# A change to a kernel

A Trainium2 kernel in raw Bass. Each change is traced through the code before it is run; then its result is given, and at the end why.

## The inputs

From the reference program:

~~~python
D_MODEL = 1024
BATCH = 1
SEQ = 1024
DEPTH = 1
DEC_BATCH = 1
DEC_SEQ = 512
PAST_LEN = 128
MIX_WIDTH = D_MODEL
HEAD_DIM = 64
D_FOURIER = MIX_WIDTH // 2
D_LRU = MIX_WIDTH - D_FOURIER
N_FOURIER_HEADS = D_FOURIER // HEAD_DIM
N_LRU_HEADS = D_LRU // HEAD_DIM
D_IN = D_FOURIER + 2 * D_LRU
CONV_WIDTH = 4
CONV_PAD_LEFT = 2
CONV_PAD_RIGHT = CONV_WIDTH - 1 - CONV_PAD_LEFT
LRU_C = 8.0
D_FF = 4 * D_MODEL
N_MOD = 6
EPS = 1e-6
kernel_name = "hybrid_fnet_rglru_adaln_encoder"
_drawn_inputs = setup_inputs
def setup_inputs(seed: int = 0) -> dict:
    key = jax.random.key(seed)
    ks = jax.random.split(key, 24)
    f32 = jnp.float32
    nrm = lambda k, shape, scale: (jax.random.normal(k, shape, f32) * scale).astype(f32)
    a0 = jax.random.uniform(ks[18], (DEPTH, 2, D_LRU), f32, 0.9, 0.999)
    return {
        "x_prompt": nrm(ks[0], (BATCH, SEQ, D_MODEL), 1.0),
        "x_sample": nrm(ks[1], (DEC_BATCH, DEC_SEQ, D_MODEL), 1.0),
        "c_prompt": nrm(ks[2], (BATCH, D_MODEL), 1.0),
        "c_sample": nrm(ks[3], (DEC_BATCH, D_MODEL), 1.0),
        "g_mix": 1.0 + nrm(ks[4], (DEPTH, D_MODEL), 0.02),
        "g_mlp": 1.0 + nrm(ks[5], (DEPTH, D_MODEL), 0.02),
        "w_mod": nrm(ks[6], (DEPTH, D_MODEL, N_MOD * D_MODEL), 0.5 * D_MODEL ** -0.5),
        "b_mod": nrm(ks[7], (DEPTH, N_MOD * D_MODEL), 0.02),
        "w_in": nrm(ks[8], (DEPTH, D_MODEL, D_IN), D_MODEL ** -0.5),
        "w_fourier": nrm(ks[9], (DEPTH, N_FOURIER_HEADS, HEAD_DIM, HEAD_DIM), HEAD_DIM ** -0.5),
        "conv_w": nrm(ks[10], (DEPTH, CONV_WIDTH, D_LRU), 0.5),
        "conv_b": nrm(ks[11], (DEPTH, D_LRU), 0.02),
        "w_rgate": nrm(ks[12], (DEPTH, 2, N_LRU_HEADS, HEAD_DIM, HEAD_DIM), HEAD_DIM ** -0.5),
        "b_rgate": nrm(ks[13], (DEPTH, 2, N_LRU_HEADS, HEAD_DIM), 0.02),
        "w_igate": nrm(ks[14], (DEPTH, 2, N_LRU_HEADS, HEAD_DIM, HEAD_DIM), HEAD_DIM ** -0.5),
        "b_igate": nrm(ks[15], (DEPTH, 2, N_LRU_HEADS, HEAD_DIM), 0.02),
        "lru_lambda": jnp.log(a0) - jnp.log1p(-a0),
        "w_out": nrm(ks[16], (DEPTH, MIX_WIDTH, D_MODEL), MIX_WIDTH ** -0.5),
        "w_ff1": nrm(ks[17], (DEPTH, D_MODEL, D_FF), D_MODEL ** -0.5),
        "w_ff2": nrm(ks[19], (DEPTH, D_FF, D_MODEL), D_FF ** -0.5),
        "g_final": 1.0 + nrm(ks[20], (D_MODEL,), 0.02),
    }
def setup_inputs(seed=0):
    import zlib
    import numpy as np
    out = dict(_drawn_inputs(seed))
    spreads = {}
    factors = {'g_mix': 8.0,
     'g_mlp': 18.057,
     'conv_b': 3.863,
     'b_rgate': 23.038,
     'b_igate': 8.0,
     'g_final': 8.049}
    for name, (base, spread) in spreads.items():
        noise = np.random.default_rng([zlib.crc32(name.encode()), seed]).standard_normal(out[name].shape)
        drawn = base * np.exp(spread * noise) if base else spread * noise
        out[name] = __import__('jax').numpy.asarray(drawn.astype(out[name].dtype))
    for name, factor in factors.items():
        out[name] = (out[name] * factor).astype(out[name].dtype)
    return out
~~~

## The kernel

This version passes the check below. Parts that the changes do not touch are left out, as marked.

~~~python
from contextlib import ExitStack
import numpy as np
import concourse.bass as bass
from concourse import mybir
F32 = mybir.dt.float32
F32R = mybir.dt.float32r
ALU = mybir.AluOpType
ACT = mybir.ActivationFunctionType
AX = mybir.AxisListType
P = 128
CH = 512
SEQS = (1024, 512)
OFFS = (0, 1024)
T = sum(SEQS)
NCH = T // CH
SEQ_OF = (0, 0, 1)
D = 1024
KD = D // P
DF = 512
FT = DF // P
# ... lines 21 to 30 left out
QC = CH // 2
HTOK = T // 2
NPAIR = NB // 2
GF = 4
REST = 4
JOBS = [(0, 0, CH)] + [(p, 0, HTOK) for p in range(1, NPAIR)]
JOBS.insert(REST + 1, (0, CH, HTOK))
NJ = len(JOBS)
A11, A12, A21, A22 = range(4)
P1, P5, P6, P2, P7, P3, P4 = range(7)
U2, C11, B11, C22, B22, C12, B12, T1, T3, T2, T4 = range(1, 12)
HI_ORDER = ((P1, P2, P3, P5, P6, P7, P4), (P1, P5, P6, P2, P3, P7, P4))
S_B11, S_T2, S_T3, S_T4, S_B21, S_T1, S_B22 = range(7)
# ... lines 44 to 46 left out
W2_PARTS = ((A11,), (A21, A22, A11), (A11, A21), (A22,), (A12,), (SUM1,), (A12, SUM2))
# ... lines 48 to 52 left out
NPOOL, NSMALL = 3, 2
SUM_AT = ({P5: 1, P6: 2, P7: 3, P4: 4}, {P5: 1, P6: 2, P4: 3, P7: 4})
BANKS = (((0, 0, CH),), ((0, CH, QC), (1, CH, QC)), ((1, 0, CH),), ((2, 0, CH),), ((2, CH, QC), (3, CH, QC)),
# ... lines 56 to 61 left out
UPAD = (0, PADL + SEQS[0] + PADR)
# ... lines 63 to 71 left out
V_GMLP = V_GMIX + KD
V_GFIN = V_GMLP + KD
V_CONVW = V_GFIN + KD
# ... lines 75 to 78 left out
NV = V_LAM + 2 * FT
SHIFT1, SCALE1, GATE1, SHIFT2, SCALE2, GATE2 = range(NMOD)
def build_encoder(nc, vec_d, xT_d, w_mod_d, w_mod1_d, w_in_d, w_gate_d, w_four_d, w_out_d, w_ff1_d, w_ff2_d,
# ... lines 82 to 87 left out
    def place(name, shape, dtype, offset):
        at[name] = offset
        return nc.alloc_sbuf_tensor_at(name, shape, dtype, offset=offset)
# ... lines 91 to 95 left out
    vec = fixed("vec", [P, NV])
# ... lines 97 to 111 left out
    QT = 4 * T
# ... lines 113 to 124 left out
    rr = place("rr", [P, T], F32, X0)
    ii = place("ii", [P, T], F32, X0 + QT)
    aa = place("aa", [P, T], F32, X0 + 2 * QT)
    qq = place("qq", [P, T], F32, X0 + 3 * QT)
    uc_at = (X0 + 4 * QT,) * (FT - 1) + (W0 + HALF + (4 * UPADW + 511) // 512 * 512,)
    uc = [place(f"uc{f}", [P, T], F32, o) for f, o in enumerate(uc_at)]
    hf = place("hf", [P, T], F32, X0 + 5 * QT)
    uc_hi = place("uc_hi", [P, T], F32R, X0 + 6 * QT)
    uc_lo = place("uc_lo", [P, T], F32R, X0 + 7 * QT)
    yr = place("yr", [P, FT, T], F32, W0)
# ... lines 135 to 137 left out
    sp = place("sp", [P, 6, 2 * FT], F32, e0 + 64)
# ... lines 139 to 169 left out
    u_f = [place("u_f0", [P, T], F32, s0 + 10240), place("u_f1", [P, T], F32, W0 + HALF),
           place("u_f2", [P, T], F32, X0 + 6 * QT), place("u_f3", [P, T], F32, X0 + 7 * QT)]
    HT = T // 2
# ... lines 173 to 233 left out
    t4b_s, t4b_lo, t4b_hi = (place(n, [P, FT, QC], dt, t4_at + 16384 + o) for n, dt, o in (
        ("t4b_s", F32, 0), ("t4b_lo", F32R, 0), ("t4b_hi", F32R, 4096)))
    def token_operand(i, part):
# ... lines 237 to 241 left out
        a, b = slice(0, QC), slice(QC, CH)
# ... lines 243 to 249 left out
    def hi_count(i, part):
        return 7 * part + HI_ORDER[part].index(i) + 1
    w1_raw = [place(f"w1_raw{b}", [P, FT * P], F32, W0 + 2048 * b) for b in range(4)]
    w1_hi = [place(f"w1_hi{i}", [P, FT * P], F32R, W0 + 8192 + 4096 * i) for i in range(4)]
    w1_lo = [place(f"w1_lo{i}", [P, FT * P], F32R, W0 + 10240 + 4096 * i) for i in range(4)]
# ... lines 255 to 260 stand in the diff
        return hid[S_T4] if j == S_B11 and q else hid[j]
    hid = [place(f"hid{j}", [P, HTOK], F32, hid_at + 3072 * o) for j, o in enumerate((0, 5, 1, 6, 3, 4, 2))]
    assert t4_at + 24576 <= W0 + 49152 and hid_at + 7 * 3072 <= nc.sbuf_usable_end
    w2_raw = [place(f"w2_raw{i}", [P, GF, CH], F32, A0 + o) for i, o in enumerate((
        0, 16384, 40960, 65536, 8192, 122880))]
    w2_hi = [place(f"w2_hi{i}", [P, GF, CH], F32R, A0 + o) for i, o in enumerate((24576, 32768))]
    w2_lo = [place(f"w2_lo{i}", [P, GF, CH], F32R, A0 + o) for i, o in enumerate((49152, 57344))]
    hin_at = (A0 + 98304, A0 + 73728, A0 + 110592)
    hin = [place(f"hin{i}", [P, GF, HTOK], F32, o) for i, o in enumerate(hin_at)]
    hin_lo = [place(f"hin_lo{i}", [P, GF, HTOK], F32R, o) for i, o in enumerate(hin_at)]
    hin_hi = [place(f"hin_hi{i}", [P, GF, HTOK], F32R, o) for i, o in enumerate((
        A0 + 131072, A0 + 86016, hid_at))]
    x2 = place("x2", [P, KD, T], F32, W0)
    fin_acc = place("fin_acc", [P, HTOK], F32, hid_at + 12288)
    fin_sq = [place(f"fin_sq{i}", [P, HTOK], F32, hid_at + 12288 + 3072 * (i + 1)) for i in range(2)]
    fin_b = place("fin_b", [P, 4, QC], F32, hin_at[1])
    fin_r = place("fin_r", [P, CH], F32, hin_at[1] + 4096)
    fin_s = place("fin_s", [P, QC], F32, hin_at[1] + 6144)
    fin_diag = place("fin_diag", [P, HTOK], F32, hid_at + 12288 + 9216)
    assert hid_at + 24576 <= nc.sbuf_usable_end
    x_mid = nc.dram_tensor("x_mid", (P, NCH, KD, CH), F32, kind="Internal").ap()
    hid_d = nc.dram_tensor("hid_all", (7, P, NPAIR, HTOK), F32, kind="Internal").ap()
    sum_d = nc.dram_tensor("w2_sums", (2, P, NPAIR, CH), F32, kind="Internal").ap()
    ps = ctx.enter_context(nc.psum_tensor("bank", [P, 8 * CH], F32))
    bank = [ps[:, i * CH:(i + 1) * CH] for i in range(8)]
    GB, MB, NBK = (4, 5, 7), 6, 7
# ... lines 287 to 346 left out
    op_sum = sem("op_sum")
    op_hi = sem("op_hi")
    op_lo = [sem(f"op_lo{i}") for i in range(7)]
    ld_w1 = [sem(f"ld_w1_{b}") for b in range(4)]
    st_x = [sem(f"st_x{c}") for c in range(NCH)]
    w1_sum, w1_hi_done, w1_lo_done = sem("w1_sum"), sem("w1_hi_done"), sem("w1_lo_done")
# ... lines 353 to 366 left out
    small_sqd = sem("small_sqd")
    last_evac, small_r = sem("last_evac"), sem("small_r")
    scaled, y_done_p = sem("scaled"), sem("y_done_p")
    y_done = sem("y_done")
# ... lines 371 to 420 left out
    def _(sp):
        sp.dma_start(vec[:], vec_d).then_inc(ld_vec, 16)
        def load_first(q):
            src = w_mod1_d[q].rearrange("p (i k n) -> p i k n", i=2, k=KD)
            parts = len(ld_first[q])
            for h in range(parts):
                ks = slice(h * KD // parts, (h + 1) * KD // parts)
                for i in range(2):
                    sp.dma_start(mod_first[q][:, i, ks, :], src[:, i, ks, :]).then_inc(ld_first[q][h], 16)
# ... lines 430 to 489 left out
        def spill(i):
            c = ORDER[i]
            sp.wait_ge(out_evac, (i + 1) * KD)
            sp.dma_start(x_mid[:, c], x[:, c]).then_inc(st_x[c], 16)
        def load_w1(q, blocks):
            pair = JOBS[q][0]
# ... lines 496 to 502 stand in the diff
                sp.wait_ge(hid_step, NHID * q + step)
                if q == 0 and step in (B11, B22):
                    sp.wait_ge(first_relu, 2 if step == B11 else 6)
            else:
                sp.wait_ge(ff1_sq, q + 1)
            sp.dma_start(hid_d[j, :, pair, c0:c1], hid_tile(j, q)[:, c0:c1]).then_inc(st_hid[j], 16)
# ... lines 509 to 521 left out
        def load_w2(n):
            j, g = divmod(n, GF)
            for at, b in enumerate(W2_PARTS[j]):
                m = first_load(n) + at
                if m < RAWS:
                    sp.wait_ge(ff1_mm, 7 * (NJ - 1) + (P1, P7, P7, P3, P7, P6)[m] + 1)
                else:
                    w2_freed(m - RAWS)
                if b < SUM1:
                    tiles = slice((b % 2) * NPAIR + GF * g, (b % 2) * NPAIR + GF * (g + 1))
                    src = w_ff2_d[tiles, :, (b // 2) * CH:(b // 2 + 1) * CH].rearrange("t p n -> p t n")
                else:
                    sp.wait_ge(st_sum[b - SUM1][g], 16)
                    src = sum_d[b - SUM1, :, GF * g:GF * (g + 1)]
                sp.dma_start(w2_raw[m % RAWS][:], src).then_inc(ld_w2[m % RAWS], 16)
        def load_hin(n):
            j, g = divmod(n, GF)
            if n < 3:
                sp.wait_ge(ff1_mm, 7 * (NJ - 1) + (P5, P3, P6)[n] + 1)
# ... lines 541 to 552 left out
                sp.dma_start(sum_d[i, :, GF * g:GF * (g + 1)], w2_raw[m % RAWS][:]).then_inc(st_sum[i][g], 16)
        spill(0)
        spill(1)
        sp.wait_ge(out_mm, 2 * KD + 2)
        load_w1(0, (A11, A21, A22, A12))
        spill(2)
# ... lines 559 to 577 stand in the diff
            if q + 1 == NJ:
                load_w2(1)
            store_hid(q, S_B22, B22)
            if q + 1 == NJ:
                load_hin(1)
            store_hid(q, S_T1, T1)
            store_hid(q, S_T3, T3)
            store_hid(q, S_T2, T2)
        store_hid(NJ - 1, S_B21, 0)
        store_hid(NJ - 1, S_T4, T4)
        load_step(2)
        sp.wait_ge(ff1_mm, 7 * NJ)
        for dst, src in ((x2[:, :, 0:CH], x_mid[:, 0]), (x2[:, :, CH:HTOK], x_mid[:, 1, :, 0:QC]),
                         (x2[:, :, HTOK:HTOK + CH], x_mid[:, 2]), (x2[:, :, HTOK + CH:T], x_mid[:, 1, :, QC:CH])):
            sp.dma_start(dst, src).then_inc(ld_xmid, 16)
# ... lines 593 to 598 left out
        for q in range(4):
            sp.wait_ge(y_done, 2 * q + 2)
            sp.dma_start(rows_of(q, 0, HTOK), x2[:, 2 * q:2 * q + 2, 0:HTOK]).then_inc(st_y[q], 16)
        def store_big(d, e):
            rows = yT_d[d * P:e * P, 2 * CH:T].rearrange("(k p) n -> p k n", p=P)
            sp.dma_start(rows, x2[:, d:e, HTOK:HTOK + CH]).then_inc(st_big, 16)
        sp.wait_ge(y_done_p, 1)
        store_big(5, 6)
        sp.wait_ge(y_done, KD + 2)
        store_big(0, 2)
        sp.wait_ge(y_done_p, 3)
        store_big(6, 8)
        sp.wait_ge(y_done, KD + 4)
# ... lines 612 to 622 stand in the diff
            sp.wait_ge(st_y[q], 32)
    @block.tensor
    def _(pe):
        def three(out, w_hi, w_lo, v_hi, v_lo, first, last):
            pe.matmul(out, w_lo, v_hi, start=first, stop=False)
            pe.matmul(out, w_hi, v_lo, start=False, stop=False)
# ... lines 629 to 642 left out
        def norm_spread(n):
            pe.wait_ge(rc_done, n + 1)
            for b in range(4):
                m = pe.matmul(norm_bank(n)[:, b * P:(b + 1) * P], rc[:, b:b + 1].to_broadcast([P, P]), ident[:],
# ... lines 647 to 859 left out
        def ff1_product(q, i):
            o = 7 * q + i
            own = 2 * (q % 2)
            buf = {P1: own, P6: own, P7: own, P4: own, P5: 1, P2: 2 - own, P3: 3}[i] * 2 * CH
            pe.wait_ge(w1_lo_done, o + 1)
            if q == 0:
                pe.wait_ge(out_evac, 2 * KD + (5 if i == P1 else 7))
# ... lines 867 to 869 left out
            if i == P1:
# ... lines 871 to 873 left out
            elif i == P2:
                after(pe, ff1_copy, 4 * q)
            elif i == P3:
                after(pe, hid_step, NHID * (q - 1) + C12)
            else:
                pe.wait_ge(ff1_copy, 4 * q + {P6: 1, P7: 2, P4: 3}[i])
            _, c0, c1 = JOBS[q]
            parts = [part for part in range(2) if c0 <= CH * part < c1]
            for part in parts:
# ... lines 883 to 885 left out
                out = ps[:, buf + CH * part:buf + (CH, HTOK)[part]]
                for kk in range(FT):
                    w = slice(kk * P, (kk + 1) * P)
                    m = three_more(out, w1_hi[o % 4][:, w], w1_lo[o % 4][:, w], v_hi[:, kk], v_lo[:, kk],
                                   i in (P1, P5, P2, P3) and kk == 0, kk == FT - 1)
            m.then_inc(ff1_mm, 1)
        for q in range(NJ):
            for i in range(7):
# ... lines 894 to 896 left out
                elif q == 0 and i == P6:
# ... lines 898 to 903 left out
        def fin_spread(h):
            pe.wait_ge(rstd_done, h + 1)
            for b in range(6):
                m = pe.matmul(ps[:, 6 * CH + b * P:6 * CH + (b + 1) * P], rc_half[:, b:b + 1].to_broadcast([P, P]),
# ... lines 908 to 955 left out
        pe.wait_ge(y_done, KD)
# ... lines 957 to 963 left out
        for i in range(4):
            pe.wait_ge(small_sqd, i + 1)
# ... lines 966 to 970 left out
        for k in (7, 3):
            for b in range(2):
                m = pe.matmul(bank[k][:, b * P:(b + 1) * P], rc_half[:, b:b + 1].to_broadcast([P, P]), ident[:],
# ... lines 974 to 976 left out
    def _(act):
# ... lines 978 to 996 left out
        def root(n):
            act.wait_ge(norm_mm, n + 1)
            after(act, rc_done, n)
            act.activation(sd[:], norm_bank(n)[:, 0:4], ACT.Sqrt, bias=eps[:], scale=1.0 / D
# ... lines 1001 to 1019 left out
        act.activation(c_sig[:], vec[:, V_C:V_C + 2 * KD], ACT.Sigmoid).then_inc(vec_act, 1)
        act.wait_ge(vec_dve, 1)
        act.activation(sp[:, 1, :], sp[:, 0, :], ACT.Exp, scale=-1.0).then_inc(vec_act, 1)
# ... lines 1023 to 1028 left out
        def front_hi(c, q):
            s = SEQ_OF[c]
            for k in (2 * q, 2 * q + 1):
                act.wait_ge(xn_done, scaled_count(c, k))
                act.activation(hi(c, k), x[:, c, k, :], ACT.Identity, bias=mod[:, SHIFT1, k, s:s + 1]
# ... lines 1034 to 1071 left out
        def evac_in(j):
            for c in range(NCH):
                n = NCH * j + c
                act.wait_ge(in_mm, in_order(n))
                src = in_bank(n)[:]
                cols = slice(c * CH, (c + 1) * CH)
                if j < 2 * FT and j % 2 == 0:
# ... lines 1079 to 1081 left out
                    act.activation(u_pad[:, o:o + CH], src, ACT.Copy).then_inc(in_evac, 1)
                elif j < 2 * FT:
                    act.activation(yr[:, j // 2, cols], src, ACT.Gelu_apprx_tanh).then_inc(in_evac, 1)
                else:
# ... lines 1086 to 1092 left out
                    act.activation(u_f[f][:, cols], src, ACT.Copy).then_inc(in_evac, 1)
# ... lines 1094 to 1111 left out
        def gate_sigmoids(g, gate):
# ... lines 1113 to 1117 left out
            for c in range(NCH):
                act.wait_ge(gate_mm, (2 * g + gate) * NCH + c + 1)
                b = vec[:, col + d * FT + f:col + d * FT + f + 1]
                act.activation(dst[:, c * CH:(c + 1) * CH], bank[GB[c]][:], ACT.Sigmoid, bias=b
                               ).then_inc(gate_sig, 1)
        def lru_coefficients(g):
# ... lines 1124 to 1128 left out
            act.activation(aa[:], rr[:], ACT.Exp, scale=decay[:, 0, w:w + 1]).then_inc(lru_a, 1)
            act.wait_ge(lru_a, g + 1)
            act.activation(rr[:], rr[:], ACT.Tanh, scale=decay[:, 1, w:w + 1]).then_inc(lru_t, 1)
# ... lines 1132 to 1144 left out
        def table_hi():
            act.wait_ge(ld_tab, 32)
            act.wait_ge(ld_sin, 32)
            for i in range(6):
                src, hi_part, _ = table_parts(i)
                act.activation(hi_part, src, ACT.Copy).then_inc(tab_hi_done, 1)
# ... lines 1151 to 1177 left out
        def pq_split_hi(f):
# ... lines 1179 to 1183 left out
            for i in range(3):
                act.wait_ge(pq_mm, 3 * f + i + 1)
                act.activation(pq_hi[b][:, i, :], bank[PQ_BANKS[f][i]][:], ACT.Copy,
                               scale=SEQS[0 if i < 2 else 1] ** -0.5).then_inc(pq_hi_done, 1)
        def edge_out():
            act.wait_ge(edge_mm, 1)
            src = bank[NBK][:, 0:2 * FT].rearrange("p (f e) -> p f e", e=2)
            for s in range(2):
                for sign in range(2):
                    m = act.activation(bias_e[:, :, s, sign], src[:, :, s], ACT.Copy,
                                       scale=SEQS[s] ** -0.5 * (1 - 2 * sign))
            m.then_inc(bias_done, 1)
        def copy_e(f):
            act.wait_ge(bias_done, 1)
            even, odd = (bank[i] for i in EO_BANKS[f % 2])
            for s in range(2):
                act.wait_ge(eo_mm, 2 * f + s + 1)
                after(act, eo_done, 2 * (f - 1) + 1 + s)
                src = bank[5] if s else even
                for sign in range(2):
                    act.activation(e_even[s][:, sign::2], src[:, sign:NE:2], ACT.Identity,
# ... lines 1205 to 1208 left out
                act.activation(edges, src[:, 0:NE:QS], ACT.Identity, bias=bias_e[:, f, s, 0:1]).then_inc(e_done, 1)
# ... lines 1210 to 1242 left out
        def modulate(n, tiles=range(KD)):
            c = chunk_of(n)
            s = SEQ_OF[c]
            for k in tiles:
                m = n * KD + k
                act.wait_ge(xn_done, xn_count(n) + k + 1)
                act.activation((h2_f, h2_r)[k // FT][:, c, k % FT, :], n_t[k % 2][:], ACT.Identity,
                               bias=mod[:, SHIFT2, k, s:s + 1]).then_inc(hhi_done, 1)
        def token_hi(i, part):
            v, v_hi, _ = token_operand(i, part)
            if i in (P1, P2, P3):
                act.wait_ge(hhi_done, (2 * NN if part else NN + (2 if i == P3 else 1)) * KD)
            else:
                act.wait_ge(op_sum, 4 * part + SUM_AT[part][i])
            act.activation(v_hi, v, ACT.Copy).then_inc(op_hi, 1)
        def split_w1_hi(q, i):
            o = 7 * q + i
            if o < 4:
                act.wait_ge(out_mm, 2 * KD + 3)
            else:
                act.wait_ge(ff1_mm, o - 3)
# ... lines 1264 to 1270 stand in the diff
            act.activation(w1_hi[o % 4][:], src[:], ACT.Copy).then_inc(w1_hi_done, 1)
        def ff1_out(q, i, j, step):
            _, c0, c1 = JOBS[q]
            buf = 2 * (q % 2) * 2 * CH
            act.wait_ge(ff1_mm, 7 * q + i + 1)
            if q > 1 or i != P1:
                after(act, hid_step, NHID * (q - 1) + step)
                after(act, st_hid[j], 16 * q)
            act.activation(hid_tile(j, q)[:, c0:c1], ps[:, buf + c0:buf + c1], ACT.Relu if i == P4 else ACT.Copy
                           ).then_inc(ff1_copy, 1)
            if i == P4:
# ... lines 1282 to 1289 left out
        for n in range(NN, 2 * NN):
# ... lines 1291 to 1295 left out
            for k in range(1, KD):
                if n == NN + 1 and k == 3:
                    token_hi(P1, 0)
                    token_hi(P2, 0)
                elif n == NN + 2 and k == 2:
                    token_hi(P3, 0)
                    split_w1_hi(0, P1)
                    token_hi(P5, 0)
                elif n == NN + 2 and k == 3:
                    token_hi(P6, 0)
                elif n == NN + 2 and k == 4:
                    token_hi(P7, 0)
                    split_w1_hi(0, P5)
                elif n == NN + 2 and k == 5:
                    split_w1_hi(0, P6)
                    split_w1_hi(0, P2)
                elif n == NN + 2 and k == 6:
                    token_hi(P4, 0)
                square(n, k)
        def split_w2_hi(n):
            m = first_load(n)
            if n < 2:
                act.wait_ge(ff1_mm, 7 * (NJ - 1) + (P1, P7)[n] + 1)
# ... lines 1319 to 1326 left out
        def split_hin_hi(n):
            act.wait_ge(ld_hin[n % 3], 16 * (n // 3 + 1))
            if n < 2:
                act.wait_ge(ff1_mm, 7 * (NJ - 1) + (P6, P3)[n] + 1)
# ... lines 1331 to 1336 left out
        def fin_square(h, e):
# ... lines 1338 to 1346 left out
            size = CH if h and e > 3 else HTOK
            act.activation((fin_acc if e == 0 else fin_sq[e % 2])[:, 0:size], x2[:, d, h * HTOK:h * HTOK + size],
                           ACT.Square).then_inc(fin_sqd, 1)
        def small_square(u, i):
            d = DD[2 * u] + i
            if u == 1 and i == 0:
                act.wait_ge(last_evac, 1)
# ... lines 1354 to 1359 stand in the diff
            act.activation(sd_half[:], bank[6][:, 0:6], ACT.Sqrt, bias=eps[:], scale=1.0 / D).then_inc(sd_done, 1)
        ff1_out(0, P1, S_B11, T1)
        split_w1_hi(0, P7)
        root(2 * NN - 1)
        split_w1_hi(0, P3)
        ff1_out(0, P6, S_T3, T2)
        split_w1_hi(0, P4)
        modulate(2 * NN - 1, range(4))
        split_w1_hi(1, P1)
        ff1_out(0, P7, S_B22, T2)
        modulate(2 * NN - 1, range(4, KD))
        token_hi(P1, 1)
        split_w1_hi(1, P5)
        token_hi(P5, 1)
        split_w1_hi(1, P6)
        first_relu_square(S_B11, B11, 1)
        first_relu_square(S_T3, B12, 3)
        ff1_out(0, P4, S_B21, T4)
        for q in range(1, NJ):
            ff1_out(q, P1, S_B11, T1)
            if q == 1:
                token_hi(P6, 1)
                split_w1_hi(1, P2)
                first_relu_square(S_B22, B22, 5)
# ... lines 1384 to 1392 stand in the diff
                split_w1_hi(q, P3)
                ff1_out(q, P6, S_T3, T2)
            split_w1_hi(q, P4)
            if q in (1, REST + 1):
                ff1_out(q, P7, S_B22, T2)
            if q + 1 < NJ:
                split_w1_hi(q + 1, P1)
# ... lines 1400 to 1402 left out
            if q not in (1, REST + 1):
                ff1_out(q, P7, S_B22, T2)
            if q + 1 < NJ:
                split_w1_hi(q + 1, P5)
                split_w1_hi(q + 1, P6)
            if q == REST:
                split_w1_hi(q + 1, P2)
            ff1_out(q, P4, S_B21, T4)
            if q + 1 < NJ and q != REST:
                split_w1_hi(q + 1, P2)
        for n in range(NSTEP):
# ... lines 1414 to 1421 left out
            elif n == 25:
                split_hin_hi(n + 2)
                for e in range(3):
                    fin_square(1, e)
                split_w2_hi(n + 2)
                fin_square(1, 3)
                for d in range(KD - NPOOL, KD):
# ... lines 1429 to 1437 stand in the diff
        act.activation(fin_diag[:, 0:CH], bank[6][:], ACT.Sqrt, bias=eps[:], scale=1.0 / D).then_inc(sd_done, 1)
        act.wait_ge(big_r, 1)
        act.activation(bank[6][:], fin_r[:], ACT.Copy).then_inc(big_ps, 1)
# ... lines 1441 to 1446 stand in the diff
        act.activation(fin_s[:], bank[3][:, 0:QC], ACT.Copy).then_inc(small_r, 1)
    @block.vector
    def _(dve):
        own = [0]
        def mark(ins):
            own[0] += 1
# ... lines 1453 to 1458 left out
        def add_square(n, k):
            after(dve, sq_added, adds_v(n) + k - 1)
            dve.wait_ge(sq_done, n * KD + k + 1)
            dve.tensor_tensor(n_acc[:], n_acc[:], n_sq[k % 2][:], ALU.add).then_inc(sq_added, 1)
# ... lines 1463 to 1466 left out
        def amplitude(dst, g, scale):
            for s in range(2):
                m = dve.scalar_tensor_tensor(dst[:, :, s], mod[:, scale, :, s], 1.0, vec[:, g:g + KD], ALU.add,
                                             ALU.mult)
            m.then_inc(amp_set, 1)
        def mod_columns(r):
            dve.wait_ge(mod_tr, NQ + r)
            src = bank[NBK][:].rearrange("p (b i h s) -> p i h b s", b=4, i=2, h=2)
            bm = vec[:, V_BMOD + 2 * r * KD:V_BMOD + 2 * (r + 1) * KD].rearrange("p (i h b) -> p i h b", i=2, h=2)
            dst = mod[:, 2 * r:2 * r + 2, :, :].rearrange("p i (h b) s -> p i h b s", h=2)
            for s in range(2):
                for i in range(2):
                    m = dve.tensor_tensor(dst[:, i, :, :, s], src[:, i, :, :, s], bm[:, i], ALU.add)
# ... lines 1480 to 1483 left out
        dve.tensor_reduce(pick[:], ident[:].rearrange("p (g r) -> p r g", g=4)[:, 0:2, :], AX.X, ALU.add)
        lam = vec[:, V_LAM:V_LAM + 2 * FT]
        chain(dve.tensor_scalar(sp[:, 2, :], lam, -1.0, None, ALU.mult))
# ... lines 1487 to 1489 left out
        for s in range(2):
            m = dve.tensor_tensor(c_silu[:, :, s], vec[:, V_C + s * KD:V_C + (s + 1) * KD],
                                  c_sig[:, s * KD:(s + 1) * KD], ALU.mult)
        m.then_inc(vec_dve, 1)
        def mod_quarter_columns(q):
            dve.wait_ge(mod_tr, q + 1)
            tiles = slice(2 * q, 2 * q + 2)
            src = bank[NBK][:, 0:8].rearrange("p (i k s) -> p i k s", i=2, k=2)
            bm = vec[:, V_BMOD:V_BMOD + 2 * KD].rearrange("p (i k) -> p i k", i=2)
            for s in range(2):
                m = dve.tensor_tensor(mod[:, 0:2, tiles, s], src[:, :, :, s], bm[:, :, tiles], ALU.add)
            m.then_inc(mod_cols, 1)
            dve.wait_ge(mod_cols, q + 1)
            for s in range(2):
                m = dve.scalar_tensor_tensor(amp1[:, tiles, s], mod[:, SCALE1, tiles, s], 1.0,
                                             vec[:, V_GMIX + 2 * q:V_GMIX + 2 * q + 2], ALU.add, ALU.mult)
# ... lines 1506 to 1512 left out
        def front_scale(c, q):
# ... lines 1514 to 1518 left out
            for k in (2 * q, 2 * q + 1):
                dve.scalar_tensor_tensor(x[:, c, k, :], x[:, c, k, :], amp1[:, k, s:s + 1], rstd_sb[c][:],
                                         ALU.mult, ALU.mult).then_inc(xn_done, 1)
        def front_lo(c, q):
            s = SEQ_OF[c]
            i = 2 * part_at[c, q]
            for k in (2 * q, 2 * q + 1):
                dve.wait_ge(hhi_done, i + k % 2 + 1)
                dve.scalar_tensor_tensor(lo(c, k), x[:, c, k, :], mod[:, SHIFT1, k, s:s + 1], hi(c, k),
                                         ALU.add, ALU.subtract).then_inc(hlo_done, 1)
        def add_squares(n, steps=range(KD - 1)):
            sq = squares(n)
            for i in steps:
# ... lines 1532 to 1536 left out
                dve.tensor_tensor(sq[:, a, :], sq[:, a, :], sq[:, b, :], ALU.add).then_inc(sq_added, 1)
# ... lines 1538 to 1575 left out
        chain(dve.tensor_scalar(sp[:, 3, :], sp[:, 1, :], 2.0, None, ALU.add))
        chain(dve.reciprocal(sp[:, 4, :], sp[:, 3, :]))
        chain(dve.tensor_tensor(sp[:, 3, :], sp[:, 1, :], sp[:, 4, :], ALU.mult))
        chain(dve.tensor_tensor(sp[:, 4, :], sp[:, 3, :], sp[:, 3, :], ALU.mult))
        chain(dve.tensor_scalar(sp[:, 5, :], sp[:, 4, :], 1.0 / 19, None, ALU.mult))
        for odd in range(17, 2, -2):
            chain(dve.scalar_tensor_tensor(sp[:, 5, :], sp[:, 5, :], 1.0 / odd, sp[:, 4, :], ALU.add, ALU.mult))
        chain(dve.scalar_tensor_tensor(sp[:, 5, :], sp[:, 5, :], 1.0, sp[:, 3, :], ALU.add, ALU.mult))
        chain(dve.tensor_scalar(sp[:, 2, :], sp[:, 2, :], 0.0, None, ALU.max))
        chain(dve.scalar_tensor_tensor(sp[:, 5, :], sp[:, 5, :], 2.0, sp[:, 2, :], ALU.mult, ALU.add))
        dve.tensor_scalar(decay[:, 0, :], sp[:, 5, :], -LRU_C, None, ALU.mult)
        dve.tensor_scalar(decay[:, 1, :], sp[:, 5, :], LRU_C, None, ALU.mult).then_inc(vec_dve, 1)
        def conv(f):
# ... lines 1589 to 1591 left out
            w = [vec[:, V_CONVW + t * FT + f:V_CONVW + t * FT + f + 1] for t in range(4)]
            b = vec[:, V_CONVB + f:V_CONVB + f + 1]
            for t in range(4):
                for s in range(2):
                    src = u_pad[:, UPAD[s] + t:UPAD[s] + t + SEQS[s]]
                    dst = uc[f][:, OFFS[s]:OFFS[s] + SEQS[s]]
                    if t == 0:
                        m = dve.tensor_scalar(dst, src, w[0], b, ALU.mult, ALU.add)
                    else:
                        m = dve.scalar_tensor_tensor(dst, src, w[t], dst, ALU.mult, ALU.add)
# ... lines 1602 to 1606 left out
        def lru_input(g):
            dve.wait_ge(gate_sig, 2 * NCH * (g + 1))
            dve.tensor_tensor(ii[:], ii[:], uc[g // 2][:], ALU.mult).then_inc(lru_ix, 1)
        def lru_root(g):
            dve.wait_ge(lru_t, g + 1)
            dve.wait_ge(lru_q, g + 1)
            chain(dve.scalar_tensor_tensor(qq[:], qq[:], 1.0, rr[:], ALU.add, ALU.mult))
            dve.tensor_scalar(qq[:], qq[:], 0.0, None, ALU.max).then_inc(lru_m2, 1)
        def lru_group(g):
# ... lines 1616 to 1618 left out
            chain(dve.tensor_tensor(ii[:], ii[:], qq[:], ALU.mult))
            dst = (hf, qq)[d]
            for s in range(2):
                o, e = OFFS[s], OFFS[s] + SEQS[s]
                cols = slice(o, e) if d == 0 else slice(e - 1, o - 1 if o else None, -1)
                m = dve.tensor_tensor_scan(dst[:, cols], aa[:, cols], ii[:, cols], 0.0, ALU.mult, ALU.add)
            m.then_inc(lru_scan, 1)
            if d == 1:
                dve.wait_ge(lru_scan, g + 1)
                chain(dve.tensor_tensor(hf[:], hf[:], qq[:], ALU.add))
                dve.wait_ge(in_evac, NCH * (2 * f + 2))
                dve.tensor_tensor(yr[:, f, :], yr[:, f, :], hf[:], ALU.mult).then_inc(lru_done, 1)
# ... lines 1631 to 1660 left out
        def edges(f):
            dve.wait_ge(in_evac, NCH * (2 * FT + f + 1))
            u = u_f[f]
            dve.tensor_tensor(edge[:, f, 0:1], u[:, QS:QS + 1], u[:, 3 * QS:3 * QS + 1], ALU.add)
            dve.tensor_copy(edge[:, f, 1:2], u[:, 5 * QS:5 * QS + 1]).then_inc(edge_done, 1)
        def make_fold(f):
# ... lines 1667 to 1673 left out
            sums = mark(dve.tensor_tensor(v[:, 3 * QS + 1:5 * QS], u[:, 1:2 * QS], u[:, 4 * QS - 1:2 * QS:-1], ALU.add))
            dve.tensor_tensor(v[:, 2 * QS + 1:3 * QS], u[:, 4 * QS + 1:5 * QS], u[:, 6 * QS - 1:5 * QS:-1], ALU.add)
# ... lines 1676 to 1680 left out
            dve.tensor_tensor(v[:, 0:QS], v[:, near], v[:, far], ALU.add)
            even = mark(dve.tensor_tensor(v[:, QS:2 * QS], v[:, near], v[:, far], ALU.subtract))
# ... lines 1683 to 1687 left out
            dve.tensor_tensor(v[:, 4 * QS + 1:5 * QS], u[:, 1:QS], u[:, 2 * QS - 1:QS:-1], ALU.add)
# ... lines 1689 to 1695 left out
        def pq_split_lo(f):
            b = f % 2
            for i in range(3):
                dve.wait_ge(pq_hi_done, 3 * f + i + 1)
                dve.scalar_tensor_tensor(pq_lo[b][:, i, :], bank[PQ_BANKS[f][i]][:], SEQS[0 if i < 2 else 1] ** -0.5,
                                         pq_hi[b][:, i, :], ALU.mult, ALU.subtract).then_inc(pq_lo_done, 1)
        def unfold(f):
            even, odd = (bank[i] for i in EO_BANKS[f % 2])
            for s in range(2):
                dve.wait_ge(e_done, 2 * f + s + 1)
                if s == 0:
                    e, o = e_even[0][:, 1:QS], even[:, NE:CH]
                    dve.tensor_tensor(yf[:, 0, f, 2:CH:2], e, o, ALU.subtract)
                    dve.tensor_tensor(yf[:, 1, f, CH - 2:0:-2], e, o, ALU.add)
                    e, o = e_odd[:], odd[:, QS:CH]
                    dve.tensor_tensor(yf[:, 0, f, 1:CH:2], e, o, ALU.subtract)
                    dve.tensor_tensor(yf[:, 1, f, CH - 1:0:-2], e, o, ALU.add).then_inc(eo_done, 1)
                else:
                    e, o = e_even[1][:, 1:QS], bank[5][:, NE:CH]
                    dve.tensor_tensor(yf[:, 2, f, 1:QS], e, o, ALU.subtract)
                    dve.tensor_tensor(yf[:, 2, f, CH - 1:QS:-1], e, o, ALU.add).then_inc(eo_done, 1)
# ... lines 1717 to 1721 left out
        def table_lo():
            chain(dve.tensor_reduce(alt[:], ident[:].rearrange("p (n t) -> p t n", t=2), AX.X, ALU.add))
# ... lines 1724 to 1728 left out
            for i in range(6):
                src, hi_part, lo_part = table_parts(i)
                dve.wait_ge(tab_hi_done, i + 1)
                dve.tensor_tensor(lo_part, src, hi_part, ALU.subtract).then_inc(tab_lo_done, 1)
# ... lines 1733 to 1760 left out
        def norm_apply(n, tiles=range(KD)):
# ... lines 1762 to 1764 left out
            for k in tiles:
                if k >= 2:
                    dve.wait_ge(hhi_done, n * KD + k - 1)
                dve.scalar_tensor_tensor(n_t[k % 2][:], x[:, c, k, :], amp2[:, k, s:s + 1], norm_bank(n)[:],
                                         ALU.mult, ALU.mult).then_inc(xn_done, 1)
        def token_sum(step, part):
            v = {i: token_operand(i, part)[0] for i in range(7)}
            dve.wait_ge(hhi_done, (2 * NN - 1 + part) * KD)
            after(dve, op_sum, 4 * part + SUM_AT[part][(P5, P6, P7, P4)[step - 1]] - 1)
            if step == 1:
                dve.wait_ge(st_x[1 if part else 0], 16)
                m = dve.tensor_tensor(v[P5], v[P7], v[P1], ALU.subtract)
            elif step == 2:
                if part == 0:
                    dve.wait_ge(st_x[2], 16)
                m = dve.tensor_tensor(v[P6], v[P3], v[P5], ALU.subtract)
            elif step == 3:
                m = dve.tensor_tensor(v[P7], v[P3], v[P7], ALU.subtract)
            else:
                dve.wait_ge(out_mm, 3 * KD if part else 2 * KD + 6)
                m = dve.tensor_tensor(v[P4], v[P2], v[P6], ALU.subtract)
            m.then_inc(op_sum, 1)
        def token_lo(i, part):
# ... lines 1788 to 1790 left out
            dve.wait_ge(op_sum, 4 * part + {P1: 1, P5: 2, P6: at[P4], P2: at[P4], P7: at[P7], P3: at[P7], P4: at[P4]}[i])
            dve.tensor_tensor(v_lo, v, v_hi, ALU.subtract).then_inc(op_lo[i], 1)
        for i in range(NCH):
# ... lines 1794 to 1796 left out
            for d in range(KD):
# ... lines 1798 to 1802 left out
                dve.scalar_tensor_tensor(x[:, c, d, :], bank[b][:], mod[:, GATE1, d, s:s + 1], x[:, c, d, :],
                                         ALU.mult, ALU.add).then_inc(out_evac, 1)
# ... lines 1805 to 1813 left out
                elif i == 2 and d == 2:
                    token_lo(P1, 0)
# ... lines 1816 to 1821 left out
                elif i == 2 and d == 6:
                    token_lo(P6, 0)
            add_square(NN + i, KD - 1)
        def hid_out(q, step):
# ... lines 1826 to 1831 left out
            if step == U2:
                dve.wait_ge(ff1_copy, 4 * q + 2)
                dve.wait_ge(ff1_mm, 7 * q + P5 + 1)
                m = dve.tensor_tensor(slot[S_T3][:, cols], out_of(1), slot[S_T3][:, cols], ALU.add)
            elif step == C11:
                dve.wait_ge(ff1_copy, 4 * q + 1)
                dve.wait_ge(ff1_mm, 7 * q + P2 + 1)
                m = dve.tensor_tensor(slot[S_B11][:, cols], out_of(2 - own), slot[S_B11][:, cols], ALU.add)
            elif step == C22:
                dve.wait_ge(ff1_copy, 4 * q + 3)
                m = dve.tensor_tensor(slot[S_B22][:, cols], out_of(1), slot[S_B22][:, cols], ALU.add)
            elif step == C12:
                dve.wait_ge(ff1_mm, 7 * q + P3 + 1)
                dve.wait_ge(hid_step, at + U2)
                m = dve.tensor_tensor(slot[S_T3][:, cols], out_of(3), slot[S_T3][:, cols], ALU.add)
            elif step in (B11, B22, B12):
                t = slot[{B11: S_B11, B22: S_B22, B12: S_T3}[step]][:, cols]
                dve.wait_ge(hid_step, at + step - 1)
                m = dve.scalar_tensor_tensor(t, t, 0.0, t, ALU.max, ALU.mult)
# ... lines 1851 to 1864 left out
            else:
                dve.wait_ge(hid_step, at + T2)
                dve.wait_ge(ff1_sq, q + 1)
                if q:
                    dve.wait_ge(st_hid[S_T4], 16 * q)
                else:
                    dve.wait_ge(st_hid[S_B11], 16)
                m = dve.tensor_tensor(slot[S_T4][:, cols], slot[S_B21][:, cols], slot[S_T2][:, cols], ALU.subtract)
            m.then_inc(hid_step, 2 if q == 0 and step in (C11, C22, C12) else 1)
        def w1_add(q, i):
            o = 7 * q + i
            dve.wait_ge(ff1_mm, o - 3)
            dve.wait_ge(w1_sum, 4 * q + (2 if i == P7 else 3))
            if i == P7:
                m = dve.tensor_tensor(w1_s[o % 4][:], w1_raw[A11][:], w1_raw[A21][:], ALU.subtract)
            else:
                dve.wait_ge(ld_w1[A12], 16 * (q + 1))
                m = dve.tensor_tensor(w1_s[o % 4][:], w1_raw[A12][:], w1_s2[:], ALU.subtract)
            m.then_inc(w1_sum, 1)
        def w2_add(n):
# ... lines 1885 to 1890 left out
            if j == 1:
                dve.tensor_tensor(raw[0], raw[0], raw[1], ALU.add).then_inc(w2_sum, 1)
# ... lines 1893 to 1901 left out
        def ff2_out(j, u):
# ... lines 1903 to 1908 left out
            for dd, o, size in BANKS[k]:
                d = FT * rows + dd
                c = slice(half * HTOK + o, half * HTOK + o + size)
                s = SEQ_OF[2] if half and o == 0 else SEQ_OF[0]
                m = dve.scalar_tensor_tensor(x2[:, d, c], ps[:, at:at + size], mod[:, GATE2, d, s:s + 1],
                                             x2[:, d, c], ALU.mult, ALU.add)
# ... lines 1915 to 1918 left out
        def fin_add(h, e):
            after(dve, fin_added, 7 * h + e - 1)
            dve.wait_ge(fin_sqd, KD * h + e + 1)
            size = CH if h and e > 3 else HTOK
            dve.tensor_tensor(fin_acc[:, 0:size], fin_acc[:, 0:size], fin_sq[e % 2][:, 0:size], ALU.add
# ... lines 1924 to 1928 left out
        def final(tiles, a, b, factor):
            for d in tiles:
                v = x2[:, d, a:b]
                dve.scalar_tensor_tensor(v, v, vec[:, V_GFIN + d:V_GFIN + d + 1], factor, ALU.mult, ALU.mult
                                         ).then_inc(y_done, 1)
        def final_first(tiles):
            dve.wait_ge(norm_bc, 2 * NN + 1)
            final(tiles, 0, HTOK, ps[:, 6 * CH:6 * CH + HTOK])
# ... lines 1937 to 1945 stand in the diff
        token_lo(P3, 0)
        norm_apply(2 * NN - 1, range(4))
        token_lo(P4, 0)
        norm_apply(2 * NN - 1, range(4, KD))
        hid_out(0, U2)
        hid_out(0, C11)
        token_sum(1, 1)
        token_lo(P1, 1)
# ... lines 1954 to 1958 left out
        token_lo(P6, 1)
        hid_out(0, T1)
        hid_out(0, T3)
        token_lo(P2, 1)
        hid_out(0, T2)
        token_sum(3, 1)
        token_lo(P7, 1)
        token_lo(P3, 1)
        token_lo(P4, 1)
        hid_out(0, T4)
        for q in range(1, NJ):
# ... lines 1970 to 1975 left out
            if q == REST:
                w1_add(q + 1, P7)
                w1_add(q + 1, P3)
            hid_out(q, T4)
# ... lines 1980 to 2014 left out
        fin_add(1, 6)
        fin_add(1, 7)
        dve.wait_ge(sd_done, 2 * NN + 2)
        dve.reciprocal(fin_r[:], fin_diag[:, 0:CH]).then_inc(big_r, 1)
        ff2_out(6, 4)
        final_big(range(KD - NPOOL))
# ... lines 2021 to 2027 stand in the diff
        pool.memset(ones[:], 1.0).then_inc(const_set, 1)
        pool.memset(eps[:], EPS).then_inc(const_set, 1)
        pool.memset(ident[:], 0.0).then_inc(pool_own, 1)
        pool.wait_ge(pool_own, 1)
        pool.affine_select(out=ident[:], in_=ident[:], compare_op=ALU.not_equal, fill=1.0, base=0,
                           pattern=[[-1, P]], channel_multiplier=1).then_inc(const_set, 1)
# ... lines 2034 to 2065 left out
        def w1_add(q, i):
            o = 7 * q + i
            if i != P6:
                if o < 4:
                    pool.wait_ge(out_mm, 2 * KD + 3)
                else:
                    pool.wait_ge(ff1_mm, o - 3)
            if i == P5:
                if q == REST + 2:
# ... lines 2075 to 2081 stand in the diff
                if q == 0:
                    pool.wait_ge(out_mm, 2 * KD + 5)
                else:
                    pool.wait_ge(w1_lo_done, 7 * q - 4)
                m = pool.tensor_tensor(w1_s2[:], w1_s[(o - 1) % 4][:], w1_raw[A11][:], ALU.subtract)
            elif i == P7:
                m = pool.tensor_tensor(w1_s[o % 4][:], w1_raw[A11][:], w1_raw[A21][:], ALU.subtract)
            else:
                pool.wait_ge(ld_w1[A12], 16 * (q + 1))
                pool.wait_ge(w1_sum, 4 * q + 2)
                m = pool.tensor_tensor(w1_s[o % 4][:], w1_raw[A12][:], w1_s2[:], ALU.subtract)
            m.then_inc(w1_sum, 1)
        def w1_split_lo(q, i):
            o = 7 * q + i
# ... lines 2096 to 2102 stand in the diff
            if n < 2:
                pool.wait_ge(ff1_mm, 7 * (NJ - 1) + (P2, P3)[n] + 1)
            pool.wait_ge(w2_hi_done, n + 1)
            pool.tensor_tensor(w2_lo[n % 2][:].rearrange("p t n -> p (t n)"),
                               w2_raw[m % RAWS][:].rearrange("p t n -> p (t n)"),
                               w2_hi[n % 2][:].rearrange("p t n -> p (t n)"), ALU.subtract).then_inc(w2_lo_done, 1)
        for q in range(NJ):
            w1_split_lo(q, P1)
            w1_add(q, P5)
            w1_add(q, P6)
# ... lines 2113 to 2122 stand in the diff
            w2_split_lo(n)
        pool.wait_ge(big_r, 1)
        for i in range(NPOOL):
            d = KD - NPOOL + i
            pool.wait_ge(scaled, i + 1)
            pool.tensor_tensor(x2[:, d, HTOK:HTOK + CH], x2[:, d, HTOK:HTOK + CH], fin_r[:], ALU.mult
                               ).then_inc(y_done_p, 1)
        pool.wait_ge(small_r, 1)
        for i in range(NSMALL):
            d = KD - NSMALL + i
            pool.wait_ge(scaled, NPOOL + i + 1)
            pool.tensor_tensor(x2[:, d, HTOK + CH:T], x2[:, d, HTOK + CH:T], fin_s[:], ALU.mult).then_inc(y_done_p, 1)
    ctx.close()
def kernel(**inputs):
# ... lines 2137 to 2139 left out
    def columns(v):
        return np.ascontiguousarray(np.asarray(v).reshape(-1, P).T)
    vec = np.concatenate([columns(v) for v in (
# ... lines 2143 to 2150 left out
    xT = np.concatenate([a["x_prompt"][0].T, a["x_sample"][0].T], axis=1)
# ... lines 2152 to 2168 left out
    for name, v in (("vec", vec), ("xT", xT), ("w_mod", a["w_mod"][0][:, 2 * D:]), ("w_mod1", w_mod1),
# ... lines 2170 to 2176 left out
    args["yT_d"] = nc.dram_tensor("out_yT", (D, T), F32, kind="ExternalOutput").ap()
# ... lines 2178 to 2180 left out
    return (np.ascontiguousarray(yT[:, :SEQS[0]].T)[None], np.ascontiguousarray(yT[:, SEQS[0]:].T)[None])
~~~

## The check

Each version is built for the chip and then run in the instruction-level simulator with its race detector on. The run must end, and the outputs must be finite and agree with the reference within bounds. A version can fail by a data race, a semaphore race, a deadlock, NaN or inf, wrong values, a read of memory that it has not written, or a refusal by the build. The simulator fills memory that was never written with NaN and refuses most reads of bytes that still belong to an earlier tile.

## Change 1, to the kernel above

~~~diff
--- before.py
+++ after.py
@@ -255,6 +255,9 @@
     w1_s = [place(f"w1_s{i}", [P, FT * P], F32, W0 + 10240 + 4096 * i) for i in range(4)]
     w1_s2 = place("w1_s2", [P, FT * P], F32, W0 + 49152)
     hid_at = W0 + 51200
+    w1_raw_even = place("w1_raw_even", [P, FT * P], F32, hid_at + 21504)
+    def w1_block(b, q):
+        return w1_raw_even if b == A22 and q in (2, 4, 6) else w1_raw[b]
     def hid_tile(j, q):
         if j == S_T4:
             return hid[S_B11]
@@ -496,7 +499,7 @@
             for b in blocks:
                 half = b % 2
                 src = w_ff1_d[(b // 2) * NPAIR + pair, :, half * FT * P:(half + 1) * FT * P]
-                sp.dma_start(w1_raw[b][:], src).then_inc(ld_w1[b], 16)
+                sp.dma_start(w1_block(b, q)[:], src).then_inc(ld_w1[b], 16)
         def store_hid(q, j, step):
             pair, c0, c1 = JOBS[q]
             if step:
@@ -559,19 +562,20 @@
         for q in range(NJ):
             if q > 0:
                 store_hid(q - 1, S_B21, 0)
-                if q > 1:
+                if q not in (1, REST + 1):
                     store_hid(q - 1, S_T4, T4)
             if q + 1 < NJ:
                 sp.wait_ge(w1_sum, 4 * q + 3)
                 sp.wait_ge(w1_lo_done, 7 * q + 1)
-                load_w1(q + 1, (A11, A21))
-                if q == 1:
-                    store_hid(0, S_T4, T4)
+                load_w1(q + 1, (A11, A21, A22) if q else (A11, A21))
+                if q in (1, REST + 1):
+                    store_hid(q - 1, S_T4, T4)
                 sp.wait_ge(w1_sum, 4 * q + 4)
                 sp.wait_ge(w1_lo_done, 7 * q + 4)
                 load_w1(q + 1, (A12,))
-                sp.wait_ge(w1_lo_done, 7 * q + 7)
-                load_w1(q + 1, (A22,))
+                if q == 0:
+                    sp.wait_ge(w1_lo_done, 7)
+                    load_w1(1, (A22,))
             else:
                 load_step(0)
             store_hid(q, S_B11, B11)
@@ -612,11 +616,11 @@
         store_big(2, 4)
         sp.wait_ge(y_done, KD + 5)
         store_big(4, 5)
-        for q in (0, 1, 3, 2):
+        for q in (1, 2, 0, 3):
             if q == 3:
                 sp.wait_ge(y_done_p, NPOOL + NSMALL)
             else:
-                sp.wait_ge(y_done, KD + 5 + 2 * q + 2)
+                sp.wait_ge(y_done, KD + 5 + (1 if q else 3))
             sp.dma_start(rows_of(q, HTOK, 2 * CH), x2[:, 2 * q:2 * q + 2, HTOK + CH:T]).then_inc(st_y[q], 16)
         sp.wait_ge(st_big, 5 * 16)
         for q in range(4):
@@ -1264,7 +1268,7 @@
             if i in (P1, P2, P4):
                 b = {P1: A11, P2: A12, P4: A22}[i]
                 act.wait_ge(ld_w1[b], 16 * (q + 1))
-                src = w1_raw[b]
+                src = w1_block(b, q)
             else:
                 act.wait_ge(w1_sum, 4 * q + {P5: 1, P6: 2, P7: 3, P3: 4}[i])
                 src = w1_s2 if i == P6 else w1_s[o % 4]
@@ -1354,6 +1358,11 @@
             else:
                 act.wait_ge(ff2_evac, NU * 6 + 5 + u)
             act.activation(fin_b[:, 2 * u + i], x2[:, d, HTOK + CH:T], ACT.Square).then_inc(small_sqd, 1)
+        def scale_small(d):
+            if d < 4:
+                act.wait_ge(small_sqd, 2)
+            act.activation(x2[:, d, HTOK + CH:T], x2[:, d, HTOK + CH:T], ACT.Identity,
+                           scale=vec[:, V_GFIN + d:V_GFIN + d + 1]).then_inc(scaled, 1)
         def fin_root(h):
             act.wait_ge(norm_mm, 2 * NN + h + 1)
             after(act, rstd_done, h)
@@ -1384,9 +1393,9 @@
                 token_hi(P2, 1)
                 token_hi(P3, 1)
                 split_w1_hi(1, P7)
-                split_w1_hi(1, P3)
                 ff1_out(1, P6, S_T3, T2)
                 token_hi(P7, 1)
+                split_w1_hi(1, P3)
                 token_hi(P4, 1)
             else:
                 split_w1_hi(q, P7)
@@ -1429,9 +1438,8 @@
                     act.wait_ge(fin_sqd, KD + 4)
                     act.activation(x2[:, d, HTOK:HTOK + CH], x2[:, d, HTOK:HTOK + CH], ACT.Identity,
                                    scale=vec[:, V_GFIN + d:V_GFIN + d + 1]).then_inc(scaled, 1)
-                for d in range(KD - NSMALL, KD):
-                    act.activation(x2[:, d, HTOK + CH:T], x2[:, d, HTOK + CH:T], ACT.Identity,
-                                   scale=vec[:, V_GFIN + d:V_GFIN + d + 1]).then_inc(scaled, 1)
+                for d in (6, 7, 4, 5):
+                    scale_small(d)
         for e in range(4, 8):
             fin_square(1, e)
         act.wait_ge(norm_mm, 2 * NN + 2)
@@ -1441,6 +1449,9 @@
         for u in range(2):
             for i in range(2):
                 small_square(u, i)
+            if u == 0:
+                for d in (2, 3):
+                    scale_small(d)
         act.wait_ge(norm_mm, 2 * NN + 3)
         act.activation(sd_half[:, 0:2], bank[7][:, 0:2], ACT.Sqrt, bias=eps[:], scale=1.0 / D).then_inc(sd_done, 1)
         act.wait_ge(norm_bc, 2 * NN + 3)
@@ -1937,9 +1948,13 @@
         def final_big(tiles):
             dve.wait_ge(big_ps, 1)
             final(tiles, HTOK, HTOK + CH, bank[6][:])
-        def final_small(tiles):
+        def final_small():
             dve.wait_ge(norm_bc, 2 * NN + 2)
-            final(tiles, HTOK + CH, T, bank[7][:, 0:QC])
+            r = bank[7][:, 0:QC].unsqueeze(1).to_broadcast([P, 4, QC])
+            dve.wait_ge(scaled, NPOOL + 6)
+            v = x2[:, 2:6, HTOK + CH:T]
+            dve.tensor_tensor(v, v, r, ALU.mult).then_inc(y_done, 1)
+            final(range(2), HTOK + CH, T, bank[7][:, 0:QC])
         token_lo(P2, 0)
         token_lo(P7, 0)
         rstd(2 * NN - 1)
@@ -2021,7 +2036,7 @@
         ff2_out(6, 5)
         dve.wait_ge(sd_done, 2 * NN + 3)
         dve.reciprocal(rc_half[:, 0:2], sd_half[:, 0:2]).then_inc(rstd_done, 1)
-        final_small(range(KD - NSMALL))
+        final_small()
     @block.gpsimd
     def _(pool):
         pool.memset(c_silu[:], 0.0).then_inc(const_set, 1)
@@ -2075,7 +2090,7 @@
                     pool.wait_ge(w1_sum, 4 * q)
                 pool.wait_ge(ld_w1[A21], 16 * (q + 1))
                 pool.wait_ge(ld_w1[A22], 16 * (q + 1))
-                m = pool.tensor_tensor(w1_s[o % 4][:], w1_raw[A21][:], w1_raw[A22][:], ALU.add)
+                m = pool.tensor_tensor(w1_s[o % 4][:], w1_raw[A21][:], w1_block(A22, q)[:], ALU.add)
             elif i == P6:
                 pool.wait_ge(ld_w1[A11], 16 * (q + 1))
                 pool.wait_ge(w1_sum, 4 * q + 1)
@@ -2096,7 +2111,7 @@
             pool.wait_ge(w1_hi_done, o + 1)
             if i == P5:
                 pool.wait_ge(w1_sum, 4 * q + 2)
-            src = {P1: w1_raw[A11], P2: w1_raw[A12], P4: w1_raw[A22], P6: w1_s2}.get(i, w1_s[o % 4])
+            src = {P1: w1_raw[A11], P2: w1_raw[A12], P4: w1_block(A22, q), P6: w1_s2}.get(i, w1_s[o % 4])
             pool.tensor_tensor(w1_lo[o % 4][:], src[:], w1_hi[o % 4][:], ALU.subtract).then_inc(w1_lo_done, 1)
         def w2_split_lo(n):
             m = first_load(n) + (2 if n // GF == 1 else 0)
@@ -2113,10 +2128,17 @@
             w1_split_lo(q, P5)
             w1_split_lo(q, P6)
             w1_split_lo(q, P2)
-            if q != REST + 1:
+            if q == 1:
+                w1_add(q, P7)
+                w1_split_lo(q, P7)
+                pool.wait_ge(op_sum, 8)
+                w1_add(q, P3)
+            elif q != REST + 1:
                 w1_add(q, P7)
                 w1_add(q, P3)
-            w1_split_lo(q, P7)
+                w1_split_lo(q, P7)
+            else:
+                w1_split_lo(q, P7)
             w1_split_lo(q, P3)
             w1_split_lo(q, P4)
         for n in range(NSTEP):
~~~

### Trace

1. The diff, hunk by hunk.
 - Adds `w1_raw_even` (`hid_at + 21504`, [P, 512] F32) and `w1_block(b, q)`, which picks it for A22 when q is 2, 4 or 6.
 - `load_w1` writes through `w1_block`.
 - The SP loop moves A22 of job q+1 next to A11 and A21 for q > 0. It drops the `w1_lo_done, 7 * q + 7` wait except at q = 0, and shifts the S_T4 store at q = 5.
 - The final small stores run in order 1, 2, 0, 3 with new `y_done` counts.
 - `split_w1_hi` takes its source from `w1_block`.
 - Adds `scale_small`, touching x2 and `scaled`; tiles 6, 7, 4, 5 are scaled early and 2, 3 after the first small squares.
 - At q = 1, ACT's P3 split goes behind `token_hi(P7, 1)`.
 - DVE's `final_small` becomes one four-tile multiply with bank 7, then tiles 0 and 1.
 - Pool's P5 add and its lo split use `w1_block`; Pool's job 1 gets a new order and a wait on `op_sum`.

2. Space of the new tile. FT * P * 4 = 2048 bytes, so it spans `hid_at` + 21504 to + 23552. The seven hid tiles end at 7 * 3072 = 21504. The kernel asserts `hid_at + 24576 <= nc.sbuf_usable_end`, so it fits. `fin_diag` starts at 12288 + 9216 = 21504 and does overlap it, but `fin_diag` belongs to the final norm, after the ff1 jobs. `hin_hi[2]` ends at `hid_at` + 12288 and `fin_sq` at + 21504. No conflict here.

3. How many jobs are there? `JOBS` has one entry for pair 0, one for each further pair, and one insert. D_FF = 4096 gives 32 tiles of 128. `w_ff1_d[(b // 2) * NPAIR + pair` splits those into two halves, so NPAIR = 16. The w2 side agrees: g runs 0 to 3 with GF = 4 tiles each, 16 in all. Hence NJ = 17 and q runs 0 to 16.

4. Which buffer holds A22 in each job? Jobs 0 and 1 use `w1_raw[A22]`; 2 even; 3 raw; 4 even; 5 raw; 6 even; 7 raw. Job 8 is not in (2, 4, 6), so it is raw, as are jobs 9 to 16. From job 7 on, consecutive jobs share one buffer.

5. First trips of the load. At q = 0 SP keeps `w1_lo_done` >= 7, so job 0's P4 lo split has read raw before job 1's block lands. At q = 1 SP waits for `w1_sum` >= 7 and `w1_lo_done` >= 8, then loads job 2 into the even buffer, while job 1 still needs raw. At q = 2 it waits for `w1_lo_done` >= 15; job 1 ended at 14, so raw is free for job 3. At q = 3, `w1_lo_done` >= 22 closes job 2's reads at 21. These trips are ordered. At q = 6, `w1_lo_done` >= 43 closes job 5's reads at 42 before job 7 goes to raw.

6. Trip q = 7. SP waits for `w1_sum` >= 31 and `w1_lo_done` >= 50, then runs `load_w1(8, (A11, A21, A22))`. The A22 destination is `w1_raw[A22]`, where job 7's block lies. Who still reads it? `w1_sum` >= 29 covers the Pool P5 add. P4 is index 6 of the product order, so o = 55. Its ACT hi split reads `src = w1_block(b, q)` before `w1_hi_done` reaches 56, and its Pool lo split reads it before `w1_lo_done` reaches 56. SP asks only for 50.

7. Does another line order those reads before the DMA? `w1_sum` >= 31 means the P5, P6 and P7 adds of job 7 are done; Pool does its P3 add and P4 lo split later. The printed SP stores before the load concern job 6 and its hid steps. The ACT P4 hi split waits for `ff1_mm` >= 52, a product after P1's split, and SP waits for nothing like it. The removed `sp.wait_ge(w1_lo_done, 7 * q + 7)` was the line that held this, and it now exists only at q = 0. So the DMA write and the two reads of `w1_raw[A22]` are unordered, and the same repeats for q = 8 to 15.

8. Is it a semaphore race instead? P4 of job 7 waits for `ld_w1[A22]` >= 128. Job 7's load alone brings it to 128, and the P5 add has already waited for that before SP issues the next load. Increments of job 8 take it from 128 to 144, so no earlier wait can be filled by them. The fault is in the bytes.

9. Pool's order at job 1. Could the `op_sum` >= 8 wait deadlock? `op_sum` totals 4 per part, so 8 is the last token sum. ACT's `token_hi(P7, 1)` waits for 4 + SUM_AT[1][P7] = 8 as well, and P3's hi split now stands behind it, so both agree. P7's lo split precedes the wait, and ACT's P7 hi split precedes `ff1_out(1, P6)`, so P7 can proceed. Some DVE lines around the fourth sum are left out; nothing printed forms a cycle.

10. Small tail, `scaled`. NPOOL 3 + tiles 6, 7, 4, 5 + tiles 2, 3 = 9 = `NPOOL + 6`. Tiles 6 and 7 are still increments 4 and 5, which Pool awaits. The DVE multiply takes x2 from SBUF and one operand from PSUM bank 7, within the Trainium skill's PSUM rule of at most one PSUM tensor input for VectorE. Shapes are [P, 4, 256] on both sides.

11. Small tail, `y_done`. It is KD + 5 = 13 before, 14 after the four-tile multiply, and 16 after tiles 0 and 1. Stores 1 and 2 (tiles 2 to 5) wait for 14, store 0 for 16, and store 3 for `y_done_p` 5. Tiles 2 and 3 are scaled after `small_sqd` >= 2; the table `DD` is left out, so which tiles those squares take is not visible, but nothing printed contradicts it.

12. Weighing. The tail, the space and job 1's order hold on the printed lines. The buffer alternation stops after job 6 while the early A22 load continues through job 16. The first meeting is job 8's DMA into `w1_raw[A22]` against job 7's P4 splits, unordered on every schedule. Values might also be wrong, but the race detector should report the unordered access first.

Verdict before the run: it fails with a data race (chance of passing: 4 in 100).

### Result

The version failed with a data race.

~~~text
RaceCondition: Single-core race (core 0)
READ(w1_raw3_208) without proper synchronization with prior op WRITE(w1_raw3_208) that updates ld_w1_3 to 144, but this READ only waited on ld_w1_3 >= 128. The prior op is SDMA packets on HWDGE queue of SP (qSPDynamicHW) engines 0,1,2,3,4,5,6,7,8,9,10,11,12,13,14,15 (#158 on engine 0).
Prior Instruction I-555 :  SP DMACopy out=[dt.float32@w1_raw3_208_set:[[512, 128], [1, 512]]] in=[dt.float32@in_w_ff1_set+3015168:[[1024, 128], [1, 512]]] queue=qSPDynamicHW mode=Copy oob_is_err=True cce_op=AluOpType.bypass single_packet=False ant_dge_precooked=True  update:S[ld_w1_3]+=16
Current Instruction I-10728 : ACT Activation wait:S[ld_w1_3]>=128 out=[dt.float32r@w1_hi3_212_set:[[512, 128], [1, 512]]] in=[dt.float32@w1_raw3_208_set:[[512, 128], [1, 512]], 0, 1, 0] func=ActivationFunctionType.Copy  update:S[w1_hi_done]++1
~~~

## Trying a fix

Steps 6 and 7 found it: `ld_w1_3` is A22's semaphore, 128 is the wait of job 7's P4 split on ACT, and 144 is job 8's load of `w1_raw[A22]`. The repair must alternate buffers through job 16, so `w1_block` is the place; all readers use it.

~~~diff
--- before.py
+++ after.py
@@ -258,5 +258,5 @@
     w1_raw_even = place("w1_raw_even", [P, FT * P], F32, hid_at + 21504)
     def w1_block(b, q):
-        return w1_raw_even if b == A22 and q in (2, 4, 6) else w1_raw[b]
+        return w1_raw_even if b == A22 and q > 0 and q % 2 == 0 else w1_raw[b]
     def hid_tile(j, q):
         if j == S_T4:
~~~

Trip q loads job q+1 into the buffer job q-1 used, and `w1_lo_done` >= 7 * q + 1 covers that job's last split. The P5 add orders successive `ld_w1[A22]` increments. Job 16 now uses the bytes `fin_diag` takes later, after ff1. No counts or space change. The remaining risk is a second fault in the left-out lines near job 1, job 5 or the small tail; the printed lines there hold. Chance of passing: 90 in 100.

The patched version passed the check.

The run confirms that alternating through job 16 cures the reported race; the patched version was not run on a chip. It adds no wait, gives up no overlap, and the even buffer stays in use later. The try's "the buffer job q-1 used" fails at q = 1: job 0 used `w1_raw[A22]`, job 2 takes `w1_raw_even`. "The repair must alternate" is too strong, since later waits would also order the reads. No run tested the other hunks alone.

## Why change 1 failed

The deciding rule comes from the code and the message: a buffer may be reloaded only after its readers on other engines are covered by a wait. In the kernel before change 1 `sp.wait_ge(w1_lo_done, 7 * q + 7)` protected the block. A chip is likely harmed too (not run). Nothing orders the DMA behind the splits, so job 8's weights can replace job 7's before they are split.

The trace in hindsight. Steps 6 and 7 decided it.

The 17 jobs in step 3 rest on an inference, because `NB` is left out. Step 9 could not see all DVE lines before the last token sum of part 1, `token_sum(3, 1)`, whose own call is printed, and step 11 could not see `DD`. The patched version changes only `w1_block` and passes, so in the simulator the job 1 order, the tail counts and the placement of `w1_raw_even` hold together with it.

To carry over. When a load is moved ahead of the wait that covered its buffer's last readers, because a second buffer now alternates, tabulate the buffer for every trip to the last. For each load, find the last earlier trip that used the same buffer, whether one or more trips back, and check that what the load still waits for covers that trip's last reader.
